# Attention unit pipeline: when each unit's q/k preparation is emitted relative to its predecessor's score blocks, guards and masks

A Trainium2 kernel in Tile, reviewed for correctness before it was run.

## The reference

~~~python
import jax, jax.numpy as jnp
from jax import lax
import numpy as np
D_MODEL = 1024
BATCH = 1
SEQ = 1024
DEPTH = 1
CHUNK = 64
LEFT_CHUNKS = 8
BAND = (LEFT_CHUNKS + 1) * CHUNK
Q_BLOCK = 128
MLA_HEADS = 8
MLA_Q_RANK = 256
MLA_KV_RANK = 128
MLA_NOPE = 64
MLA_ROPE = 32
MLA_QK = MLA_NOPE + MLA_ROPE
MLA_V = 64
ROPE_THETA = 10000.0
CA_HEADS = 8
CA_HEAD_DIM = 64
REL_CLIP = 128
D_MIX = MLA_HEADS * MLA_V + CA_HEADS * CA_HEAD_DIM
D_IN = MLA_Q_RANK + MLA_KV_RANK + MLA_ROPE + 3 * CA_HEADS * CA_HEAD_DIM
D_FF = 2816
CONV_WIDTH = 3
N_MOD = 6
EPS = 1e-6
NEG_INF = -1e30
kernel_name = "hybrid_mla_chunkband_convffn_adaln"
def rmsnorm(x, g):
    xf = x.astype(jnp.float32)
    y = xf * lax.rsqrt(jnp.mean(xf * xf, axis=-1, keepdims=True) + EPS)
    return (y * g.astype(jnp.float32)).astype(x.dtype)
def modulate(h, shift, scale):
    return h * (1 + scale[:, None, :]) + shift[:, None, :]
def rope(x, positions):
    half = x.shape[-1] // 2
    inv = jnp.power(ROPE_THETA, -jnp.arange(half, dtype=jnp.float32) / half)
    ang = positions.astype(jnp.float32)[..., None] * inv
    cos = jnp.cos(ang)[:, :, None, :]
    sin = jnp.sin(ang)[:, :, None, :]
    xf = x.astype(jnp.float32)
    x1, x2 = xf[..., :half], xf[..., half:]
    out = jnp.concatenate([x1 * cos - x2 * sin, x2 * cos + x1 * sin], axis=-1)
    return out.astype(x.dtype)
def mla_attention(q, k, v):
    B, S, H, Dq = q.shape
    nqb = S // Q_BLOCK
    scale = Dq ** -0.5
    key_chunk = jnp.arange(S) // CHUNK
    qb = q.reshape(B, nqb, Q_BLOCK, H, Dq).swapaxes(0, 1)
    def block(args):
        qi, i = args
        s = jnp.einsum('bqhd,bkhd->bhqk', qi, k,
                       preferred_element_type=jnp.float32) * scale
        q_chunk = (i * Q_BLOCK + jnp.arange(Q_BLOCK)) // CHUNK
        mask = key_chunk[None, :] <= q_chunk[:, None]
        s = jnp.where(mask[None, None], s, NEG_INF)
        p = jax.nn.softmax(s, axis=-1).astype(v.dtype)
        return jnp.einsum('bhqk,bkhd->bqhd', p, v)
    o = lax.map(block, (qb, jnp.arange(nqb)))
    return o.swapaxes(0, 1).reshape(B, S, H * v.shape[-1])
def chunk_attention(q, k, v, rel_bias):
    B, S, H, D = q.shape
    nc = S // CHUNK
    pad = LEFT_CHUNKS * CHUNK
    scale = D ** -0.5
    k_pad = jnp.pad(k, ((0, 0), (pad, 0), (0, 0), (0, 0)))
    v_pad = jnp.pad(v, ((0, 0), (pad, 0), (0, 0), (0, 0)))
    qi = jnp.arange(CHUNK)
    kj = jnp.arange(BAND)
    rel = (pad + qi[:, None]) - kj[None, :]
    bias = rel_bias[:, jnp.clip(rel, -REL_CLIP, REL_CLIP) + REL_CLIP].astype(jnp.float32)
    qc = q.reshape(B, nc, CHUNK, H, D).swapaxes(0, 1)
    def one_chunk(args):
        qch, ci = args
        kb = lax.dynamic_slice_in_dim(k_pad, ci * CHUNK, BAND, axis=1)
        vb = lax.dynamic_slice_in_dim(v_pad, ci * CHUNK, BAND, axis=1)
        s = jnp.einsum('bqhd,bkhd->bhqk', qch, kb,
                       preferred_element_type=jnp.float32) * scale + bias[None]
        valid = kj >= (LEFT_CHUNKS - ci) * CHUNK
        s = jnp.where(valid[None, None, None, :], s, NEG_INF)
        p = jax.nn.softmax(s, axis=-1).astype(vb.dtype)
        return jnp.einsum('bhqk,bkhd->bqhd', p, vb)
    o = lax.map(one_chunk, (qc, jnp.arange(nc)))
    return o.swapaxes(0, 1).reshape(B, S, H * D)
def causal_dwconv(u, w, b):
    S = u.shape[1]
    up = jnp.pad(u, ((0, 0), (CONV_WIDTH - 1, 0), (0, 0)))
    out = up[:, 0:S] * w[0]
    for j in range(1, CONV_WIDTH):
        out = out + up[:, j:j + S] * w[j]
    return out + b
def setup_inputs(seed: int = 0) -> dict:
    key = jax.random.key(seed)
    ks = jax.random.split(key, 24)
    f32 = jnp.float32
    def nrm(k, shape, fan_in):
        return jax.random.normal(k, shape, f32) * (fan_in ** -0.5)
    def gain(k, shape):
        return 1.0 + 0.05 * jax.random.normal(k, shape, f32)
    L = DEPTH
    x = jax.random.normal(ks[0], (BATCH, SEQ, D_MODEL), f32)
    c = jax.random.normal(ks[1], (BATCH, D_MODEL), f32)
    offsets = jax.random.randint(ks[2], (BATCH, 1), 0, 4096, dtype=jnp.int32)
    positions = (offsets + jnp.arange(SEQ, dtype=jnp.int32)[None, :]).astype(jnp.int32)
    return {
        "x": x,
        "c": c,
        "positions": positions,
        "w_ada": nrm(ks[3], (L, D_MODEL, N_MOD * D_MODEL), D_MODEL),
        "b_ada": 0.02 * jax.random.normal(ks[4], (L, N_MOD * D_MODEL), f32),
        "g_attn_norm": gain(ks[5], (L, D_MODEL)),
        "w_in": nrm(ks[6], (L, D_MODEL, D_IN), D_MODEL),
        "g_q_latent": gain(ks[7], (L, MLA_Q_RANK)),
        "g_kv_latent": gain(ks[8], (L, MLA_KV_RANK)),
        "w_q_up": nrm(ks[9], (L, MLA_Q_RANK, MLA_HEADS * MLA_QK), MLA_Q_RANK),
        "w_kv_up": nrm(ks[10], (L, MLA_KV_RANK, MLA_HEADS * (MLA_NOPE + MLA_V)), MLA_KV_RANK),
        "g_mla_q": gain(ks[11], (L, MLA_QK)),
        "g_mla_k": gain(ks[12], (L, MLA_QK)),
        "g_ca_q": gain(ks[13], (L, CA_HEAD_DIM)),
        "g_ca_k": gain(ks[14], (L, CA_HEAD_DIM)),
        "rel_bias": 0.5 * jax.random.normal(ks[15], (L, CA_HEADS, 2 * REL_CLIP + 1), f32),
        "w_out": nrm(ks[16], (L, D_MIX, D_MODEL), D_MIX),
        "g_mlp_norm": gain(ks[17], (L, D_MODEL)),
        "w_up": nrm(ks[18], (L, D_MODEL, 2 * D_FF), D_MODEL),
        "conv_w": nrm(ks[19], (L, CONV_WIDTH, 2 * D_FF), CONV_WIDTH),
        "conv_b": 0.02 * jax.random.normal(ks[20], (L, 2 * D_FF), f32),
        "w_down": nrm(ks[21], (L, D_FF, D_MODEL), D_FF),
    }
def reference(x, c, positions, w_ada, b_ada, g_attn_norm, w_in, g_q_latent, g_kv_latent,
              w_q_up, w_kv_up, g_mla_q, g_mla_k, g_ca_q, g_ca_k, rel_bias, w_out,
              g_mlp_norm, w_up, conv_w, conv_b, w_down):
    B, S, _ = x.shape
    split_pts = [MLA_Q_RANK, MLA_Q_RANK + MLA_KV_RANK, MLA_Q_RANK + MLA_KV_RANK + MLA_ROPE]
    for l in range(DEPTH):
        mod = jnp.dot(jax.nn.silu(c), w_ada[l]) + b_ada[l]
        sh_a, sc_a, g_a, sh_m, sc_m, g_m = jnp.split(mod, N_MOD, axis=-1)
        h = modulate(rmsnorm(x, g_attn_norm[l]), sh_a, sc_a)
        proj = jnp.dot(h, w_in[l])
        q_lat, kv_lat, k_rope, ca_qkv = jnp.split(proj, split_pts, axis=-1)
        q = jnp.dot(rmsnorm(q_lat, g_q_latent[l]), w_q_up[l]).reshape(B, S, MLA_HEADS, MLA_QK)
        kv = jnp.dot(rmsnorm(kv_lat, g_kv_latent[l]), w_kv_up[l]).reshape(B, S, MLA_HEADS, MLA_NOPE + MLA_V)
        k_nope, v = kv[..., :MLA_NOPE], kv[..., MLA_NOPE:]
        k = jnp.concatenate(
            [k_nope, jnp.broadcast_to(k_rope[:, :, None, :], (B, S, MLA_HEADS, MLA_ROPE))], axis=-1)
        q = rmsnorm(q, g_mla_q[l])
        k = rmsnorm(k, g_mla_k[l])
        q = jnp.concatenate([q[..., :MLA_NOPE], rope(q[..., MLA_NOPE:], positions)], axis=-1)
        k = jnp.concatenate([k[..., :MLA_NOPE], rope(k[..., MLA_NOPE:], positions)], axis=-1)
        o_mla = mla_attention(q, k, v)
        ca = ca_qkv.reshape(B, S, 3, CA_HEADS, CA_HEAD_DIM)
        cq = rmsnorm(ca[:, :, 0], g_ca_q[l])
        ck = rmsnorm(ca[:, :, 1], g_ca_k[l])
        cv = ca[:, :, 2]
        o_ca = chunk_attention(cq, ck, cv, rel_bias[l])
        mixed = jnp.dot(jnp.concatenate([o_mla, o_ca], axis=-1), w_out[l])
        x = x + g_a[:, None, :] * mixed
        h = modulate(rmsnorm(x, g_mlp_norm[l]), sh_m, sc_m)
        u = causal_dwconv(jnp.dot(h, w_up[l]), conv_w[l], conv_b[l])
        gate, val = jnp.split(u, 2, axis=-1)
        x = x + g_m[:, None, :] * jnp.dot(jax.nn.silu(gate) * val, w_down[l])
    return x
_drawn_inputs = setup_inputs
def setup_inputs(seed=0):
    import zlib
    import numpy as np
    out = dict(_drawn_inputs(seed))
    spreads = {}
    factors = {'g_attn_norm': 8.0,
     'g_q_latent': 8.0,
     'g_kv_latent': 5.771,
     'g_mla_q': 8.0,
     'g_mla_k': 8.0,
     'g_ca_q': 8.0,
     'g_ca_k': 8.0,
     'conv_b': 18.254,
     'g_mlp_norm': 6.295}
    for name, (base, spread) in spreads.items():
        noise = np.random.default_rng([zlib.crc32(name.encode()), seed]).standard_normal(out[name].shape)
        drawn = base * np.exp(spread * noise) if base else spread * noise
        out[name] = __import__('jax').numpy.asarray(drawn.astype(out[name].dtype))
    for name, factor in factors.items():
        out[name] = (out[name] * factor).astype(out[name].dtype)
    return out
~~~

## The kernel before

This version produced NaN or inf:

~~~text
NonfiniteError: dt.float32@tc00_1_7_1650_set:[[512, 128], [1, 128]]_acted has 1 nonfinite elements, 0.006103515625%
~~~

Parts that the change does not touch are left out, as marked.

~~~python
import math
from contextlib import ExitStack
import numpy as np
import concourse.bacc as bacc
import concourse.bass as bass
import concourse.tile as tile
from concourse import mybir
from concourse.bass_utils import run_bass_kernel_spmd
from concourse.masks import make_identity
F32 = mybir.dt.float32
F32R = mybir.dt.float32r
F16 = mybir.dt.float16
BF16 = mybir.dt.bfloat16
I32 = mybir.dt.int32
AF = mybir.ActivationFunctionType
ALU = mybir.AluOpType
AX = mybir.AxisListType
PSUM = bass.MemoryType.PSUM
MUL, ADD, SUB, MIN, MAX = ALU.mult, ALU.add, ALU.subtract, ALU.min, ALU.max
P = 128
D = 1024
S = 1024
NT = S // P
ND = D // P
FF = 2816
NF = FF // P
EPS = 1e-6
BIG = 1e30
QR, KVR, ROPE, NOPE, VD = 256, 128, 32, 64, 64
QK = NOPE + ROPE
HD = 64
NM = QR + KVR + ROPE
GRP = 2
GSTEP, LAG = 2, 4
DEPTH = 2
OFF_S, OFF_V = 400, 200
TB = 1
HI_ON, HL_BUFS = "pa", 3
PSCALE, VSCALE = 2.0 ** 4, 2.0 ** 14
R_CA, R_MLA = 1.35, 0.45
C_C, C_GA, C_GM, C_B, C_GQL, C_GKL = 0, 8, 16, 24, 72, 74
C_CAQ, C_CAK, C_MQ, C_MK = 75, 76, 77, 78
C_INV, C_RQ, C_RK = 79, 95, 127
C_RB = 159
C_CV = 167
NC_PACK = C_CV + 44 * 4
TWO_PI = 2.0 * math.pi
MAGIC = 12582912.0
def _grid(x, q):
    return round(x / q) * q
def layer_kernel(ctx, tc, I, out):
# ... lines 52 to 66 left out
    cst = ctx.enter_context(tc.tile_pool(name="cst", bufs=1))
    dram = ctx.enter_context(tc.tile_pool(name="dram", bufs=1, space=bass.MemoryType.DRAM))
    oT_d = dram.tile([ND, P, S], F32, name="oT_d")
    part_d = dram.tile([NT, P, D], F32, name="part_d")
    ga_d = dram.tile([P, D], F32, name="ga_d")
    x1_d = dram.tile([NT, P, D], F32, name="x1_d")
    g_d = dram.tile([NF, P, S], F32, name="g_d")
    pk = cst.tile([P, NC_PACK], F32, name="pk")
    sp.dma_start(pk[:], I["pack"])
    pos_i = cst.tile([P, NT], I32, name="pos_i")
    sp.dma_start(pos_i[:], I["pos"])
    ident = cst.tile([P, P], F32, name="ident")
    make_identity(nc, ident)
    ones = cst.tile([P, P], F32, name="ones")
    pool.memset(ones[:], 1.0)
    nhalf = cst.tile([P, 1], F32, name="nhalf")
    pool.memset(nhalf[:], -0.5)
    nlps = cst.tile([P, 1], F32, name="nlps")
    pool.memset(nlps[:], -math.log(PSCALE))
    modT = cst.tile([P, 4, ND], F32, name="modT")
    cs = cst.tile([P, ND], F32, name="cs")
    act.activation(cs[:], pk[:, C_C:C_C + ND], AF.Silu)
    gk_ca = cst.tile([P, 1], F32, name="gk_ca")
    dve.scalar_tensor_tensor(gk_ca[:], pk[:, C_CAQ:C_CAQ + 1], -(HD ** -0.5),
                             pk[:, C_CAK:C_CAK + 1], op0=MUL, op1=MUL)
    gk_m = cst.tile([P, 1], F32, name="gk_m")
# ... lines 93 to 99 left out
    right = tc.tile_pool(name="hw", bufs=1, side="right")
    hw = right.__enter__()
    att_pg = tc.tile_pool(name="apg", bufs=1, side="left")
    apg = att_pg.__enter__()
    tabq = apg.tile([P, NT, 64], F32, name="tabq")
    tabk = apg.tile([P, NT, 64], F32, name="tabk")
    kr = apg.tile([P, NT, ROPE], F32, name="kr")
    ssr = cst.tile([P, NT], F32, name="ssr")
    psA = tc.tile_pool(name="psA", bufs=1, space=PSUM)
    ps = psA.__enter__()
    startp = tc.tile_pool(name="start", bufs=1, side="left")
    st = startp.__enter__()
    def rtile(name, shape=(P, 512), dt=F32):
        return apg.tile(list(shape), dt, name=name, tag="R", bufs=4)
    def qtile(name):
        return apg.tile([P, 512], F32, name=name, tag="sq", bufs=2)
    def atile(name):
        return apg.tile([P, 256], F32, name=name, tag="A", bufs=3)
    def pgtile(shape, dt, name):
        return apg.tile(shape, dt, name=name, tag="pg", bufs=6)
# ... lines 120 to 136 left out
    def load_w(name, src, ncol, he="a", ssw=None):
        tiles = []
        for k in range(ND):
            if ncol <= 256:
                w = hw.tile([P, 2, 256], F32R, name=f"{name}s{k}", tag="ws", bufs=16)
                hi, lo = w[:, 0, :ncol], w[:, 1, :ncol]
            else:
                wh = hw.tile([P, 512], F32R, name=f"{name}h{k}", tag="ws", bufs=16)
                wl = hw.tile([P, 512], F32R, name=f"{name}l{k}", tag="ws", bufs=16)
                hi, lo = wh[:, :ncol], wl[:, :ncol]
            for c0 in range(0, ncol, 256):
                c = slice(c0, min(c0 + 256, ncol))
                raw = hw.tile([P, 256], F32, name=f"{name}r{k}_{c0}", tag="wr", bufs=3)
# ... lines 150 to 155 left out
                lo_of("p", lo[:, c], rw, hi[:, c])
            tiles.append((hi, lo))
        return tiles
    xs = []
    ssx = cst.tile([P, NT], F32, name="ssx")
    rx = cst.tile([P, NT], F32, name="rx")
    for t in range(NT):
        xt = pgtile([P, D], F32, f"x{t}") if t < 4 else st.tile([P, D], F32, name=f"x{t}", tag="x", bufs=4)
        sp.dma_start(xt[:], I["x"][t * P:(t + 1) * P, :])
        xs.append(xt)
    wada = []
    def load_ada(d):
        for i in range(2):
            w = st.tile([P, D], F32, name=f"adaw_{d}_{i}", tag="wa", bufs=5)
            sp.dma_start(w[:], I["w_ada_a"][d, i])
            wada.append(w)
    csb = st.tile([P, D], F32, name="csb")
    sp.dma_start(csb[:], I["c_rep"])
    act.activation(csb[:], csb[:], AF.Silu)
    bsc = st.tile([P, ND], F32, name="bsc")
    dve.tensor_scalar(bsc[:], pk[:, C_B + 8:C_B + 16], 1.0, None, op0=ADD)
    load_ada(0)
    for t in range(NT):
        xt = xs[t]
        junk = st.tile([P, D], mybir.dt.bfloat16, name=f"xj{t}", tag="hv", bufs=2)
# ... lines 181 to 183 left out
    def rope_tables():
        buf = [st.tile([P, 4, NT, 16], F32, name=f"rt{i}") for i in range(6)]
# ... lines 186 to 206 left out
        pf = cst.tile([P, NT], F32, name="pf")
# ... lines 208 to 241 left out
    def mod_transpose(src, k, h, row, pspool, psum_tag, pb, hpool, tag, tmp, nbuf, heng, leng):
        pt = pspool.tile([P, 512], F32, name=f"ht_ps{row}_{k}_{h}", tag=psum_tag, bufs=pb)
        for j in range(4):
            pe.transpose(pt[:, j * P:(j + 1) * P], src(j), ident[:])
        pg = hpool.tile([P, 2, 512], F32R, name=f"hT{row}_{k}_{h}", tag=tag, bufs=nbuf)
        a, b = modT[:, row, k:k + 1], modT[:, row + 1, k:k + 1]
        v = tmp.tile([P, 512], F32, name=f"hv{row}_{k}_{h}", tag="hv", bufs=2)
# ... lines 249 to 257 left out
    qk0s = ps.tile([P, 1024], F32, name="qk0_s", tag="S", bufs=1)
    qk0t = [ps.tile([P, 512], F32, name=f"qk0_{i}", tag="ST", bufs=2) for i in range(2)]
    qk0 = [qk0s[:, :512], qk0s[:, 512:], qk0t[0][:], qk0t[1][:]]
    for d in range(ND):
        if d + 1 < ND:
            load_ada(d + 1)
        tmp = cst.tile([P, 1], F32, name=f"adat{d}", tag="adat", bufs=2)
# ... lines 265 to 268 left out
        for h in range(2):
            hT[d, h] = mod_transpose(lambda j: xs[4 * h + j][:, d * P:(d + 1) * P], d, h, 0, ps, ("T", "pv")[h], 1,
                                     hw, "hT", st, 16, "ap"[h], "pv"[h])
        for t in range(NT):
# ... lines 273 to 278 left out
    att = tc.tile_pool(name="att", bufs=1, side="left", reuse_waits="tile")
    at = att.__enter__()
    vscale = {}
    def pow2_scale(nm, ssw, b2, n, fac):
        t = cst.tile([P, 3, ND], F32, name=f"vs{nm}")
        dve.tensor_tensor(t[:, 0, :n], ssw, b2, op=MUL)
        pt = ps.tile([P, 512], F32, name=f"vsp{nm}", tag="mm", bufs=2)
# ... lines 286 to 289 left out
        ab = cst.tile([P, 2], F32, name=f"vab{nm}")
# ... lines 291 to 297 left out
    hb = cst.tile([P, ND], F32, name="hb")
    dve.tensor_tensor(hb[:], modT[:, 1, :], modT[:, 1, :], op=MUL)
    hb2 = cst.tile([P, ND], F32, name="hb2")
    dve.tensor_tensor(hb2[:], modT[:, 0, :], modT[:, 0, :], op=MUL)
    dve.scalar_tensor_tensor(hb[:], hb[:], 1.0 / D, hb2[:], op0=MUL, op1=ADD)
    gb2 = cst.tile([P, 1], F32, name="gb2")
    dve.tensor_tensor(gb2[:], pk[:, C_GKL:C_GKL + 1], pk[:, C_GKL:C_GKL + 1], op=MUL)
    def qk_norm(src_psum, nm, qn, j0):
# ... lines 306 to 309 left out
        ss = cst.tile([P, 8], F32, name=f"ss{nm}", tag="ss", bufs=4)
        r = cst.tile([P, 8], F32, name=f"r{nm}", tag="rr", bufs=4)
# ... lines 312 to 323 left out
    def f_qk(p):
# ... lines 325 to 327 left out
        for t in range(0, NT, 2):
            pt = ps.tile([P, 512], F32, name=f"ipq{p}_{t}", tag="mm", bufs=2)
            yield from proj2(pt, t, w, 256)
            qk_norm(pt[:], f"{p}_{t}", qns[p, t // 4], t % 4)
    def v_tile(pl, name, tag, bufs):
        v = pl.tile([P, 4, 2, 3, 64], F16, name=name, tag=tag, bufs=bufs)
# ... lines 334 to 341 left out
    def f_v(pp):
        ssw = cst.tile([P, ND], F32, name=f"ssw{pp}")
        w = load_w(f"wv{pp}_", I["w_v"][pp], 256, ssw=ssw)
        for t in range(0, NT, 2):
# ... lines 346 to 349 left out
            pt = ps.tile([P, 512], F32, name=f"ipv{pp}_{t}", tag="mm", bufs=2)
# ... lines 351 to 361 left out
    def f_ada():
        for m in (2, 3, 4):
            for n in range(4):
# ... lines 365 to 377 left out
                pt = ps.tile([P, 512], F32, name=f"p_ada{m}_{n}", tag="mm", bufs=2)
# ... lines 379 to 407 left out
    def f_m():
        w = load_w("wm_", I["w_m"], NM)
        lat = {}
        for t in range(NT):
            h, j = divmod(t, 4)
            sl = slice(j * P, (j + 1) * P)
            pt = ps.tile([P, 512], F32, name=f"mp_{t}", tag="mm", bufs=2)
# ... lines 415 to 418 left out
            ss = cst.tile([P, 2], F32, name=f"mss_{t}", tag="ss", bufs=4)
            r = cst.tile([P, 2], F32, name=f"mr_{t}", tag="rr", bufs=4)
# ... lines 421 to 429 left out
            if j == 3:
                for b in range(3):
                    ptt = ps.tile([P, 512], F32, name=f"lt_ps{h}_{b}", tag="mm", bufs=2)
# ... lines 433 to 440 left out
    G = {}
    def g4(shape, dt, name):
        return G["4"].tile(shape, dt, name=name, tag="G4", bufs=8)
    def g3(shape, dt, name):
        return G["3"].tile(shape, dt, name=name, tag="G3", bufs=16)
    mq, mk, mv = {}, {}, {}
    def f_up(gr):
        if gr == 0:
            right.__exit__(None, None, None)
            for i in "4v3":
                G["cm" + i] = tc.tile_pool(name="gp" + i, bufs=1, side="right", reuse_waits="tile")
                G[i] = G["cm" + i].__enter__()
        wq = []
        for k in range(2):
# ... lines 455 to 458 left out
            lo_of("p", w[:, 1, :384], raw[:, :384], w[:, 0, :384])
            wq.append(w)
        raw = qtile(f"wkr{gr}")
        sp.dma_start(raw[:], I["w_kvu"][gr])
        ssw = cst.tile([P, 1], F32, name=f"sswm{gr}")
# ... lines 464 to 471 left out
        for t in range(NT):
# ... lines 473 to 478 left out
            pt = ps.tile([P, 512], F32, name=f"qu{gr}_{t}", tag="mm", bufs=2)
# ... lines 480 to 485 left out
            ss = cst.tile([P, 4], F32, name=f"uss{gr}_{t}", tag="ss", bufs=4)
            r = cst.tile([P, 4], F32, name=f"ur{gr}_{t}", tag="rr", bufs=4)
# ... lines 488 to 493 left out
            pt = ps.tile([P, 512], F32, name=f"ku{gr}_{t}", tag="mm", bufs=2)
# ... lines 495 to 503 left out
            ss = cst.tile([P, 4], F32, name=f"kss{gr}_{t}", tag="ss", bufs=4)
            r = cst.tile([P, 4], F32, name=f"kr{gr}_{t}", tag="rr", bufs=4)
# ... lines 506 to 512 left out
    def load_wo(k0, n, he, le):
        ws = []
        for k in range(k0, k0 + 4):
# ... lines 516 to 520 left out
            lo_of(le, w[:, 1], raw[:], w[:, 0])
            ws.append(w)
        return ws
    def f_oca():
        for n in range(2):
            ws = load_wo(4, n, "a", "p")
            for t in range(NT):
# ... lines 528 to 532 left out
                pt = ps.tile([P, 512], F32, name=f"oc{t}_{n}", tag="mm", bufs=2)
# ... lines 534 to 537 left out
    NK, NQ = 3, 2
    kts = [at.tile([P, 2, 512], F32R, name=f"kt{i}") for i in range(NK)]
    qts = [at.tile([P, 2, 512], F32R, name=f"qt{i}") for i in range(NQ)]
    identr = at.tile([P, P], F32R, name="identr")
    dve.tensor_copy(identr[:], ident[:])
    mk_q = at.tile([P, P], F32R, name="mk_q")
    mk_k = at.tile([P, P], F32R, name="mk_k")
# ... lines 545 to 549 left out
    mz = at.tile([P, QK + 4], F32, name="mz")
# ... lines 551 to 553 left out
    def turned(src, rows, nm):
        pt = ps.tile([P, 512], F32, name=f"{nm}_ps", tag="T", bufs=TB)
# ... lines 556 to 561 left out
    def load_bias(hd):
        rb = pk[:, C_RB + hd:C_RB + hd + 1]
        raw = at.tile([P, 256], F32, name=f"biasg{hd}", tag="br", bufs=1)[:]
        sp.dma_start(raw, I["bias"][hd])
        bg = at.tile([P, 256], F32R, name=f"bg{hd}", tag="bg", bufs=1)
        dve.tensor_scalar(bg[:], raw, rb, -1.0, op0=SUB, op1=MUL)
        pool.memset(f32(bg[0:64, 192:256]), BIG)
        raw = at.tile([P, 256], F32, name=f"biast{hd}", tag="br", bufs=1)[:]
# ... lines 570 to 572 left out
        bt = at.tile([P, 2, 256], F32R, name=f"bt{hd}", tag="bt", bufs=1)
# ... lines 574 to 576 left out
    class Unit:
# ... lines 578 to 588 left out
        def guard(u, j):
# ... lines 590 to 596 left out
            if n1:
                segs.append((512, max(lo, 4) * P - 512, n1, 1))
            q = slice(j * P, (j + 1) * P)
            rows = P if u.band else QK
            with tc.high_priority(offset=OFF_S):
                s = ps.tile([P, 1024], F32, name=f"s{u.nm}_{i}", tag="S", bufs=1)
                last = None
                for x, (c, ko, w, kh) in enumerate(segs):
                    last = pe.matmul(s[:, c:c + w], u.q[:rows, 0, q], kpages[u.nm, kh][:rows, 0, ko:ko + w],
                                     start=True, stop=True)
                if u.band:
                    bg = biases[u.hd][0]
                    w = min(n, 256)
                    pc = [(c0 + n - w, 256 - w, w)] if (n1 == 0 or n1 >= 256) else \
                        [(c0 + n - 256, 0, 128), (c0 + n - 128, 128, 128)]
                    for c, bo, w in pc:
                        last = pe.matmul(s[:, c:c + w], identr[:], bg[:, bo:bo + w], start=False, stop=True,
                                         skip_group_check=True)
                trail.append(last.ins)
                if u.band:
                    if i >= 4:
                        dve.memset(s[64:128, c0:c0 + 64], BIG)
                else:
                    dve.memset(s[0:64, c0 + n - 64:c0 + n], BIG)
                dve.tensor_reduce(mz[:, QK + j:QK + j + 1], s[:, c0:c0 + n], axis=AX.X, op=MIN)
            return sum(w / 2.4 + 12 for _, _, w, _ in segs) + (110 if u.band else 0)
        def mrow(u):
            r = u.row
            with tc.high_priority(offset=OFF_S):
                pt = turned(lambda j: mz[:, QK + j - r:QK + j + 1], r + 1, f"mr{u.nm}_{u.g}")
                act.activation(u.q[r:r + 1, u.slot], pt[r:r + 1], AF.Identity, scale=-1.0, bias=nlps[r:r + 1])
            return 4 * 110
        def st(u, x):
            b, t0, t1 = u.blocks[x]
            w = (t1 - t0 + 1) * P
            kt = u.kpage(b)
            kc = slice((b % 4) * P, (b % 4 + 1) * P)
            qc = slice((t0 - 4 * u.g) * P, (t0 - 4 * u.g) * P + w)
            nm = f"{u.nm}_{u.g}_{b}"
            r = u.row
            with tc.high_priority(offset=OFF_S):
                s = ps.tile([P, 512], F32, name=f"t{nm}", tag="ST", bufs=2)
                todo = []
                if u.band:
                    todo.append((0, w, kt[:, 0, kc], u.q[:, 0, qc]))
                    todo.append((0, w, kt[:r + 1, 1, kc], u.q[:r + 1, 1, qc]))
                    if b >= t0:
                        bt = biases[u.hd][1]
                        wb = min(256, w)
                        todo += [(0, wb, identr[:], bt[:, a, :wb]) for a in range(2)]
                    elif b + 1 >= t0:
                        bt = biases[u.hd][1]
                        todo += [(0, P, identr[:], bt[:, a, P:2 * P]) for a in range(2)]
                    if t1 == b + 4:
                        todo.append((w - P, w, mk_k[:], mk_q[:]))
                else:
                    todo.append((0, w, kt[:r + 1, 0, kc], u.q[:r + 1, 0, qc]))
                    todo.append((0, w, kt[:r, 0, kc], u.q[:r, 1, qc]))
                    todo.append((0, w, kt[:r, 1, kc], u.q[:r, 0, qc]))
                    if b >= t0:
                        todo.append((0, P, mk_k[:], mk_q[:]))
                todo.append(todo.pop(1))
                for y, (c0, c1, l, m) in enumerate(todo):
                    last = pe.matmul(s[:, c0:c1], l, m, start=(y == 0), stop=(y == len(todo) - 1))
                trail.append(last.ins)
                p = at.tile([P, 512], F32, name=f"p{nm}", tag="P", bufs=2)
                act.activation(p[:, :w], s[:, :w], AF.Exp, scale=-1.0)
                hl = at.tile([P, 2, 512], F16, name=f"hl{nm}", tag="HL", bufs=HL_BUFS)
                cnt[0] += 1
                if HI_ON[cnt[0] % len(HI_ON)] == "a":
                    act.activation(hl[:, 0, :w], s[:, :w], AF.Exp, scale=-1.0)
                else:
                    hi_of("p", hl[:, 0, :w], p[:, :w])
                dve.tensor_tensor(hl[:, 1, :w], p[:, :w], hl[:, 0, :w], op=SUB)
                u.hl[x] = hl
            return sum(max(107, (c1 - c0) / 2.4 + 12) for c0, c1, _, _ in todo)
        def val(u, x):
            b, t0, t1 = u.blocks[x]
            w = (t1 - t0 + 1) * P
            c = slice((t0 - 4 * u.g) * P, (t0 - 4 * u.g) * P + w)
            v, y = u.vst(b)
            w1, w2 = (v[:, y, a, u.odd:u.odd + 2].rearrange("p c b -> p (c b)") for a in range(2))
            hl = u.hl.pop(x)
            with tc.high_priority(offset=OFF_V):
                if x == 0:
                    u.pv = ps.tile([P, 512], F32, name=f"pv{u.nm}_{u.g}", tag="pv", bufs=1)
                end = x == len(u.blocks) - 1
                pe.matmul(u.pv[:, c], w1, hl[:, 0, :w], start=(x == 0), stop=False)
                pe.matmul(u.pv[:, c], w1, hl[:, 1, :w], start=False, stop=False)
                last = pe.matmul(u.pv[:, c], w2, hl[:, 0, :w], start=False, stop=end)
                trail.append(last.ins)
                if end:
                    ri = at.tile([P, 512], F32, name=f"ri{u.nm}_{u.g}", tag="ri", bufs=1)
                    r0, r1 = (slice(64, 128), slice(0, 64)) if u.odd else (slice(0, 64), slice(64, 128))
                    act.activation(ri[r0], u.pv[r1], AF.Ln)
                    act.activation(ri[r0], ri[r0], AF.Exp, scale=-1.0)
                    dve.scalar_tensor_tensor(ri[r0], u.pv[r0], vscale[u.vs][1][r0], ri[r0], op0=MUL, op1=MUL)
                    sp.dma_start(u.dst_d[:, u.g * 512:(u.g + 1) * 512], ri[r0])
            return 3 * (w / 2.4 + 3)
    def ca_unit(n, p, o, g):
        u = Unit(n, f"c{p}{o}", g, True, o, lambda b: (vts[p, b // 4], b % 4),
                 oT_d[4 + p][64 * o:64 * o + 64], ("c", p // 2))
        u.hd = 2 * p + o
        def prep():
            with tc.high_priority(offset=OFF_S):
                if g == 0:
                    load_bias(u.hd)
                qn = qns[p, g]
                head = lambda off: lambda j: qn[:, j, off + 64 * o:off + 64 * o + 64]
                pt = turned(head(0), 64, f"q{p}{o}_{g}")
                act.activation(u.q[0:64, 0], pt[0:64], AF.Copy)
                act.activation(u.q[64:128, 0], pt[0:64], AF.Copy)
                dve.tensor_tensor(u.q[0:64, 1], pt[0:64], f32(u.q[0:64, 0]), op=SUB)
                pt = turned(head(128), 64, f"k{p}{o}_{g}")
                gk = gk_ca[0:64]
                act.activation(u.k[0:64, 0], pt[0:64], AF.Copy, scale=gk)
                hi_of("p", u.k[0:64, 1], f32(u.k[0:64, 0]))
                dve.scalar_tensor_tensor(u.k[64:128, 0], pt[0:64], gk, f32(u.k[0:64, 0]), op0=MUL, op1=SUB)
            return 8 * 110
        u.prep = prep
        u.need = [f"qk{p}"] if p else []
        u.needv = [f"v{p // 2}"]
        return u
    def mla_unit(n, gr, hh, g):
        u = Unit(n, f"m{gr}{hh}", g, False, hh % 2,
                 lambda b: (mv[gr, b // 2], 2 * (b % 2) + hh // 2),
                 oT_d[2 * gr + hh // 2][64 * (hh % 2):64 * (hh % 2) + 64], ("m", gr))
        def prep():
            with tc.high_priority(offset=OFF_S):
                if gr == hh == g == 0:
                    pool.memset(f32(mk_k[32:33, 0:64]), 0.0)
                    pool.memset(f32(mk_k[0:1, 64:128]), BIG)
                pt = turned(lambda j: mq[gr, (4 * g + j) // 2][:, j % 2, hh, :], QK, f"mq{gr}{hh}_{g}")
                act.activation(u.q[:QK, 0], pt[:QK], AF.Copy)
                dve.tensor_tensor(u.q[:QK, 1], pt[:QK], f32(u.q[:QK, 0]), op=SUB)
                pt = turned(lambda j: mk[gr, (4 * g + j) // 2][:, j % 2, hh, :], QK, f"mk{gr}{hh}_{g}")
                if gr == 0 and hh < 2:
                    pool.memset(f32(u.k[QK:QK + 1, 0]), 1.0)
                act.activation(u.k[:QK, 0], pt[:QK], AF.Copy, scale=gk_m[:QK])
                dve.scalar_tensor_tensor(u.k[:QK, 1], pt[:QK], gk_m[:QK], f32(u.k[:QK, 0]), op0=MUL, op1=SUB)
            return 8 * 110
        u.prep = prep
        u.need = [f"up{gr}"] if g == 0 else ["up1"]
        u.needv = []
        return u
    fillers = [("v0", f_v(0)), ("qk1", f_qk(1)), ("qk2", f_qk(2)), ("v1", f_v(1)), ("qk3", f_qk(3)),
               ("m", f_m()), ("up0", f_up(0)), ("up1", f_up(1)), ("oca", f_oca())]
    done = set()
    side = [f_ada()]
    nside = [0]
    def fill_step():
        while fillers:
            key, gen = fillers[0]
            try:
                c = next(gen)
            except StopIteration:
                done.add(key)
                fillers.pop(0)
                continue
            if key not in ("v0", "up0", "up1", "oca"):
                nside[0] += c
                while nside[0] > 2000:
                    nside[0] -= 2000
                    next(side[0], None)
            return c
        return None
    def need(keys):
        for k in keys:
            while k not in done:
                fill_step()
                if not fillers:
                    break
    debt = [0.0]
    def pace(cost, ratio):
        debt[0] += cost * ratio
        while debt[0] > 0:
            c = fill_step()
            if c is None:
                debt[0] = 0.0
                return
            debt[0] -= c
    specs = [(ca_unit, p, o, g) for p in range(4) for o in range(2) for g in range(2)]
    specs += [(mla_unit, gr, hh, g) for gr in range(2) for hh in range(4) for g in range(2)]
    units = [f(n, *x) for n, (f, *x) in enumerate(specs)]
    U = len(units)
    late = []
    def ready(u):
        need(u.need)
        return u.prep()
    def value():
        u, x = late.pop(0)
        if x == 0:
            need(u.needv)
        return u.val(x)
    for _ in range(16):
        fill_step()
    ready(units[0])
    for j in range(4):
        units[0].guard(j)
    units[0].mrow()
    ready(units[1])
    for n, u in enumerate(units):
        tasks = []
        if n + 1 < U:
            v = units[n + 1]
            tasks += [lambda j=j, v=v: v.guard(j) for j in range(4)] + [v.mrow]
        if n + 2 < U:
            tasks.append(lambda v=units[n + 2]: ready(v))
        nb = len(u.blocks)
        ratio = R_CA if u.band else R_MLA
        for x in range(nb):
            cost = u.st(x)
            late.append((u, x))
            if len(late) > DEPTH:
                cost += value()
            while len(tasks) > 6 * (nb - 1 - x) // nb:
                cost += tasks.pop(0)()
            pace(cost, ratio)
    while late:
        pace(value(), R_MLA)
    need(["oca"])
    for _ in side[0]:
        pass
    wo = [load_wo(0, n, "a", "v" if n else "p") for n in range(2)]
    att.__exit__(None, None, None)
    att_pg.__exit__(None, None, None)
    psA.__exit__(None, None, None)
    G["cm3"].__exit__(None, None, None)
    G["cmv"].__exit__(None, None, None)
    gbp = tc.tile_pool(name="gB", bufs=1, side="right", reuse_waits="tile")
    gb = gbp.__enter__()
    xpool = tc.tile_pool(name="xp", bufs=1, side="left", reuse_waits="tile")
    xp = xpool.__enter__()
    psB = tc.tile_pool(name="psB", bufs=1, space=PSUM, reuse_waits="tile")
    ps2 = psB.__enter__()
    gmbc = xp.tile([P, D], F32, name="gmbc")
    hpl = tc.tile_pool(name="h2p", bufs=1, side="left", reuse_waits="tile")
    h2p = hpl.__enter__()
    tbp = tc.tile_pool(name="tb", bufs=1, side="left", reuse_waits="tile")
    tb = tbp.__enter__()
    B, v0, hpools = {}, {}, [h2p]
    def mod_T(k, h):
        pt = ps2.tile([P, 512], F32, name=f"ht_ps2_{k}_{h}", tag="hT", bufs=2)
        for j in range(4):
            pe.transpose(pt[:, j * P:(j + 1) * P], xn2[4 * h + j][:, k * P:(k + 1) * P], ident[:])
        v = tb.tile([P, 512], F32, name=f"hv2_{k}_{h}", tag="v", bufs=11)
        act.activation(v[:], pt[:], AF.Identity, scale=modT[:, 2, k:k + 1], bias=modT[:, 3, k:k + 1])
        return v
    def bpage(nm, k, v, le):
        pg = hpools[-1].tile([P, 2, 512], F32R, name=f"{nm}_{k}")
        hi_of("a", pg[:, 0], v[:])
        lo_of(le, pg[:, 1], v[:], pg[:, 0])
        B[nm, k] = pg
    ss2 = cst.tile([P, NT], F32, name="ss2")
    r2 = cst.tile([P, NT], F32, name="r2")
    xn2 = {}
    gabc = gb.tile([P, D], F32, name="gabc")
    sp.dma_start(gabc[:], ga_d[:])
    for t in range(NT):
        lo = gb.tile([P, 4, P], F32R, name=f"ol{t}", tag="ol", bufs=3)
        hi = gb.tile([P, 4, P], F32R, name=f"oh{t}", tag="oh", bufs=3)
        sp.dma_start(f32(lo[:]), oT_d[0:4, :, t * P:(t + 1) * P].rearrange("k p t -> p k t"))
        hi_of("a", hi[:], f32(lo[:]))
        lo_of("p", lo[:], f32(lo[:]), hi[:])
        x1 = tb.tile([P, D], F32, name=f"x1_{t}", tag="x1", bufs=6)
        sp.dma_start(x1[:], I["x"][t * P:(t + 1) * P, :])
        pa = gb.tile([P, D], F32, name=f"pa{t}", tag="pa", bufs=3)
        sp.dma_start(pa[:], part_d[t])
        pt = ps2.tile([P, 1024], F32, name=f"op{t}", tag="op", bufs=3)
        for n in range(2):
            gemm3(pt[:, n * 512:(n + 1) * 512],
                  [(hi[:, k], lo[:, k], wo[n][k][:, 0], wo[n][k][:, 1]) for k in range(4)])
        dve.tensor_tensor(pa[:], pa[:], pt[:], op=ADD)
        dve.tensor_tensor(pa[:], pa[:], gabc[:], op=MUL)
        (dve if t % 2 else pool).tensor_tensor(x1[:], x1[:], pa[:], op=ADD)
        sp.dma_start(x1_d[t], x1[:])
        act.activation(pa[:], x1[:], AF.Square, accum_out=ss2[:, t:t + 1])
        rsqrt_mean(r2[:, t:t + 1], ss2[:, t:t + 1], D)
        xn2[t] = x1
        scale_pool(x1[:], x1[:], r2[:, t:t + 1])
        if t % 4 == 3:
            h = t // 4
            if h == 0:
                for k in range(ND):
                    v0[k] = mod_T(k, 0)
                    bpage("b11" if k < 4 else "b21", k % 4, v0[k], "v" if k % 2 else "p")
    gbp.__exit__(None, None, None)
    G["cm4"].__exit__(None, None, None)
    bp2 = tc.tile_pool(name="bp2", bufs=1, side="right", reuse_waits="tile")
    hpools.append(bp2.__enter__())
    for k in range(4):
        b12, b22 = mod_T(k, 1), mod_T(k + 4, 1)
        t3 = tb.tile([P, 512], F32, name=f"t3_{k}", tag="v", bufs=11)
        dve.tensor_tensor(t3[:], b22[:], b12[:], op=SUB)
        bpage("t3", k, t3, "p")
        dve.tensor_tensor(b12[:], b12[:], v0[k][:], op=SUB)
        bpage("t1", k, b12, "v")
        bpage("b22", k, b22, "p")
        dve.tensor_tensor(b22[:], b22[:], b12[:], op=SUB)
        bpage("t2", k, b22, "v")
        dve.tensor_tensor(v0[k + 4][:], v0[k + 4][:], b22[:], op=SUB)
        bpage("t4", k, v0[k + 4], "p")
    tbp.__exit__(None, None, None)
    psB.__exit__(None, None, None)
    mlp = tc.tile_pool(name="mlp", bufs=1, side="right", reuse_waits="tile")
    mp = mlp.__enter__()
    psC = tc.tile_pool(name="psC", bufs=1, space=PSUM, reuse_waits="tile")
    ps3 = psC.__enter__()
    MB = {"raw": 3, "s": 5, "ws": 7, "c": 2, "u": 2}
    def mt(tag, shape, name, dt=F32):
        return mp.tile(list(shape), dt, name=name, tag=tag, bufs=MB[tag])
    def bank(tag, name, n=1):
        return ps3.tile([P, n * 512], F32, name=name, tag=tag, bufs=1)
    def gate_row():
        acc = mt("u", [P, D], "adacc5")
        for k in range(ND):
            w = mt("raw", [P, D], f"adaw5_{k}")
            sp.dma_start(w[:], I["w_ada"][k * P:(k + 1) * P, 5 * D:6 * D])
            if k == 0:
                dve.tensor_scalar(acc[:], w[:], cs[:, 0:1], None, op0=MUL)
            else:
                dve.scalar_tensor_tensor(acc[:], w[:], cs[:, k:k + 1], acc[:], op0=MUL, op1=ADD)
        for h in range(2):
            pt = bank("G", f"p_gm{h}")
            gate_bcast(pt[:], acc[:, h * 512:(h + 1) * 512], 5 * D + h * 512, 512, lambda n: mt("s", [P, 512], n))
            act.activation(gmbc[:, h * 512:(h + 1) * 512], pt[:], AF.Copy)
    def split(src, nm):
        w = mt("ws", [P, 2, 512], nm, F32R)
        hi_of("a", w[:, 0], src)
        lo_of("p", w[:, 1], src, w[:, 0])
        return w
    def product(pt, w, b):
        for k in range(4):
            sh, sl = w[:, 0, k * P:(k + 1) * P], w[:, 1, k * P:(k + 1) * P]
            pg = B[b, k]
            pe.matmul(pt, sh, pg[:, 0], start=(k == 0), stop=False)
            pe.matmul(pt, sh, pg[:, 1], start=False, stop=False)
            pe.matmul(pt, sl, pg[:, 0], start=False, stop=(k == 3))
    def conv(c, ch):
        cv = C_CV + 4 * ch
        u = mt("u", [P, S], f"u{ch}")
        act.activation(u[:], c, AF.Identity, scale=pk[:, cv + 2:cv + 3], bias=pk[:, cv + 3:cv + 4])
        dve.scalar_tensor_tensor(u[:, 1:], c[:, :S - 1], pk[:, cv + 1:cv + 2], u[:, 1:], op0=MUL, op1=ADD)
        dve.scalar_tensor_tensor(u[:, 2:], c[:, :S - 2], pk[:, cv:cv + 1], u[:, 2:], op0=MUL, op1=ADD)
        return u
    def ff_tile(j):
        raw = []
        for i in range(2):
            r = mt("raw", [P, D], f"wu{i}_{j}")
            sp.dma_start(r[:], I["w_up"][i * NF + j].rearrange("p k m -> p (k m)"))
            raw.append(r)
        a11, a12, a21, a22 = raw[0][:, :512], raw[0][:, 512:], raw[1][:, :512], raw[1][:, 512:]
        p1, p5, p6 = (bank(n, f"{n}_{j}") for n in ("p1", "p5", "p6"))
        p27, p34 = bank("p27", f"p27_{j}", 2), bank("p34", f"p34_{j}", 2)
        c = mt("c", [P, 7, 512], f"c{j}")
        product(p1[:], split(a11, f"wa{j}"), "b11")
        act.activation(c[:, 0], p1[:], AF.Copy)
        product(p27[:, :512], split(a12, f"wb{j}"), "b21")
        t3 = mt("s", [P, 512], f"ws3_{j}")
        dve.tensor_tensor(t3[:], a11, a21, op=SUB)
        product(p27[:, 512:], split(t3[:], f"wc{j}"), "t3")
        dve.tensor_tensor(a21, a21, a22, op=ADD)
        dve.tensor_tensor(a11, a21, a11, op=SUB)
        product(p6[:], split(a11, f"wd_{j}"), "t2")
        dve.tensor_tensor(c[:, 6], c[:, 0], p6[:], op=ADD)
        dve.tensor_tensor(c[:, 0::5][:, 0:2], c[:, 0::6][:, 0:2], p27[:].rearrange("p (a b) -> p a b", a=2), op=ADD)
        product(p5[:], split(a21, f"we{j}"), "t1")
        dve.tensor_tensor(c[:, 3:5], c[:, 5:7], p5[:].unsqueeze(1).to_broadcast([P, 2, 512]), op=ADD)
        product(p34[:, 512:], split(a22, f"wf{j}"), "t4")
        dve.tensor_tensor(a12, a12, a11, op=SUB)
        product(p34[:, :512], split(a12, f"wg{j}"), "b22")
        dve.tensor_tensor(c[:, 1:3], c[:, 4:6], p34[:].rearrange("p (a b) -> p a b", a=2), op=ADD)
        cg = c[:, 0:2].rearrange("p a b -> p (a b)")
        cv = c[:, 2:4].rearrange("p a b -> p (a b)")
        ug, uv = conv(cg, j), conv(cv, NF + j)
        act.activation(ug[:], ug[:], AF.Silu)
        dve.tensor_tensor(ug[:], ug[:], uv[:], op=MUL)
        sp.dma_start(g_d[j], ug[:])
    for j in range(NF):
        ff_tile(j)
        if j == 2:
            gate_row()
    for h in range(2):
        wide = [bank(n, f"dn{n}_{h}", 2) for n in ("p27", "p34")]
        pts = [[w[:, :512], w[:, 512:]] for w in wide]
        for x in (("p1", "p6"), ("p5", "G")):
            pts.append([bank(n, f"dn{n}_{h}")[:] for n in x])
        for j in range(NF):
            raw = mt("raw", [P, D], f"wd{h}_{j}")
            sp.dma_start(raw[:], I["w_down"][j * P:(j + 1) * P, :])
            dve.tensor_tensor(raw[:], raw[:], gmbc[:], op=MUL)
            w = [split(raw[:, n * 512:(n + 1) * 512], f"wds{h}_{j}{n}") for n in range(2)]
            gr = mt("s", [P, 512], f"gr{h}_{j}")
            sp.dma_start(gr[:], g_d[j][:, h * 512:(h + 1) * 512])
            g = mt("ws", [P, 2, 512], f"g{h}_{j}", F32R)
            hi_of("a", g[:, 0], gr[:])
            lo_of("v", g[:, 1], gr[:], g[:, 0])
            for t in range(4):
                sh, sl = g[:, 0, t * P:(t + 1) * P], g[:, 1, t * P:(t + 1) * P]
                for n in range(2):
                    pe.matmul(pts[t][n], sh, w[n][:, 0], start=(j == 0), stop=False)
                    pe.matmul(pts[t][n], sh, w[n][:, 1], start=False, stop=False)
                    pe.matmul(pts[t][n], sl, w[n][:, 0], start=False, stop=(j == NF - 1))
# ... lines 1000 to 1011 left out
def _inputs(a):
    f = lambda n: np.ascontiguousarray(a[n][0])
    def cols(v):
        return np.ascontiguousarray(v.reshape(-1, P).T)
# ... lines 1016 to 1028 left out
    pack = np.concatenate([
        cols(a["c"][0]), cols(f("g_attn_norm")), cols(f("g_mlp_norm")), cols(f("b_ada")),
        cols(f("g_q_latent")), cols(f("g_kv_latent")),
        np.tile(f("g_ca_q"), 2)[:, None], np.tile(f("g_ca_k"), 2)[:, None],
# ... lines 1033 to 1054 left out
def build(arrays):
    nc = bacc.Bacc("TRN2", target_bir_lowering=False, num_devices=1)
    I = {k: nc.dram_tensor(k, v.shape, mybir.dt.from_np(v.dtype), kind="ExternalInput").ap()
         for k, v in arrays.items()}
    out = nc.dram_tensor("out_0_dram", (S, D), F32, kind="ExternalOutput").ap()
# ... lines 1060 to 1069 left out
~~~

## The change

The change moves preparation of an attention unit (bias load, turned q and k pages) from two units ahead to one unit ahead. During unit n the side tasks become prep of unit n+1, then its four guard passes, then its guard row, spread between the score blocks of unit n. With two q tiles and three k tiles, the prep then only writes pages whose last reader has already been emitted. The other engine work, pacing and fillers stay as they were.

~~~diff
--- before.py
+++ after.py
@@ -793,16 +793,13 @@
     ready(units[0])
     for j in range(4):
         units[0].guard(j)
     units[0].mrow()
-    ready(units[1])
     for n, u in enumerate(units):
         tasks = []
         if n + 1 < U:
             v = units[n + 1]
-            tasks += [lambda j=j, v=v: v.guard(j) for j in range(4)] + [v.mrow]
-        if n + 2 < U:
-            tasks.append(lambda v=units[n + 2]: ready(v))
+            tasks += [lambda v=v: ready(v)] + [lambda j=j, v=v: v.guard(j) for j in range(4)] + [v.mrow]
         nb = len(u.blocks)
         ratio = R_CA if u.band else R_MLA
         for x in range(nb):
             cost = u.st(x)
~~~

## The check

The check is the build for the chip, then a run in the instruction-level simulator with its race detector on. The run must end, and the outputs must be finite and agree with the reference within bounds. The ways it can end:

A. it passes
B. a data race: two accesses to the same memory (SBUF, PSUM or DRAM) that nothing orders, a PSUM bank conflict among them
C. a semaphore race: a wait that different increments can meet, or an increment or clear that is not ordered with a wait and can change what the wait sees
D. deadlock or hang: instructions wait on each other for ever, whether the build finds the cycle, the simulator stops, or the run times out
E. NaN or inf turns up in an output or on the way
F. wrong values: finite, but they differ from the reference by more than the check allows
G. a read of memory that was never written or still holds another tile's data, or an access out of bounds
H. the build refuses the kernel: no space, an operand or instruction that the hardware rules do not allow, or a check of the builder such as low-precision accumulation
I. the chip stops the program with an error

## The review, before the run

**Why the earlier version overflowed.** The pop rule is `while len(tasks) > 6 * (nb - 1 - x) // nb`. With `nb = 8`, x=6 gives 6*1//8 = 0, so every task is emitted before `st(7)`. The old last task for unit 1 was `ready(units[3])`. Assuming the left-out `Unit` picks pages as n % NQ and n % NK, that rewrites `qts[1]` and `kts[0]` while unit 1 still owes block 7. Block `tc00_1_7` then mixes a foreign q with unit 1's guard, which matches the reported name.

**q and k pages now.** Prep of n+1 writes `qts[(n+1)%2]`, last read by unit n-1, whose `st` calls are all emitted. It writes `kts[(n+1)%3]`, while unit n reads at most pages n-1 and n. Guards of n+1 read pages n and n+1. Safe.

**Guard row and `mz`.** Guards, then `mrow`, stay in order and precede unit n+1's first `st`; at x = nb-1 the bound is 0. Safe.

**Bias tiles (`bg`, `bt`, `br`, all bufs=1).** In a g=1 unit, `load_bias(hd+1)` is emitted after `st(0)`, while blocks b=4..7 still read the old `bt`. The new `bt` waits for the old tile's release. Those score matmuls do not depend on the new `bt`, so there is no cycle. All readers of the old `bg` are emitted earlier. The old order had the same shape and built.

**PSUM.** S takes 2 banks, ST 2, T 1, pv 1 and mm 2, eight in all, unchanged. For `pv`, the Trainium skill's "PSUM — Partial Sum Buffer" says a first matmul clears the written-bits of the whole bank, so later columns overwrite.

**`f_oca` reading `oT_d`.** Unit 15's last value step is emitted at unit 16, x=1. `ready(units[17])` needs `up1` at x=0, and the step that finishes `up1` can start `oca`. t=4 is the first tile needing unit 15. How far the pacing has driven `oca` by then is not counted here.

**Mask tile `mk_k`: least trust.** One tile serves both attention kinds. Band blocks use it under `if t1 == b + 4`. MLA uses it for diagonal blocks. The switch sits in the prep of unit 16:
`pool.memset(f32(mk_k[32:33, 0:64]), 0.0)` and `pool.memset(f32(mk_k[0:1, 64:128]), BIG)`.
The initial fill is left out, but clearing row 32, keys 0:64, only makes sense if that row is the band's left-edge mask.

Unit 15 is the last band unit (p=3, o=1, g=1), with blocks b=0..7. For b=0..3, t1 = b+4, so all four need the band mask. The new task list has six entries and x=0 gives 6*7//8 = 5, so `ready(units[16])` is emitted straight after `st(0)`. Blocks 1, 2 and 3 then read the MLA mask. Tile orders the memset faithfully before those matmuls, so no race is reported; the data are simply the wrong mask. The old order had this too, but failed earlier, at unit 1.

**Effect in numbers.** With gains near 8 on q and k, scores have a spread near 64.
- In each of three tiles, 64 second-half queries gain 64 keys that the guard excluded with `dve.memset(s[64:128, c0:c0 + 64], BIG)`. `p` is 16·exp(excess), and fp16 `hl` overflows once the excess passes ln(65504/16) ≈ 8.3. About one query in ten has its new maximum there, mostly by more than 8: about four infinities per block.
- In each tile, 64 first-half queries lose a valid chunk holding their maximum one time in nine. If the gap exceeds about 20, all fp16 weights flush to zero, the row sum is 0, and `act.activation(ri[r0], u.pv[r1], AF.Ln)` gives -inf.

Either way a non-finite value is almost certain in unit 15, well before the output comparison.

**Other checks.** The `u.k[QK:QK + 1, 0]` ones rows are set for units 16..19, covering all three k tiles. Shapes and dtypes are untouched.

Chances: A 13%, B 1%, C 1%, D 4%, E 70%, F 7%, G 2%, H 1%, I 1%.

Forecast: E

## The result

The version produced NaN or inf.

~~~text
NonfiniteError: hlc31_1_2_5914 has 7 nonfinite elements, 0.014241536458333334%
~~~

## The repair

A later version passed the same check. Against the failing version:

~~~diff
--- before.py
+++ after.py
@@ -31,19 +31,19 @@
 HD = 64
 NM = QR + KVR + ROPE
 GRP = 2
 GSTEP, LAG = 2, 4
 DEPTH = 2
 OFF_S, OFF_V = 400, 200
 TB = 1
 HI_ON, HL_BUFS = "pa", 3
 PSCALE, VSCALE = 2.0 ** 4, 2.0 ** 14
-R_CA, R_MLA = 1.35, 0.45
+R_CA, R_MLA = 1.17, 0.42
 C_C, C_GA, C_GM, C_B, C_GQL, C_GKL = 0, 8, 16, 24, 72, 74
 C_CAQ, C_CAK, C_MQ, C_MK = 75, 76, 77, 78
 C_INV, C_RQ, C_RK = 79, 95, 127
 C_RB = 159
 C_CV = 167
 NC_PACK = C_CV + 44 * 4
 TWO_PI = 2.0 * math.pi
 MAGIC = 12582912.0
 def _grid(x, q):
@@ -578,18 +578,19 @@
         def __init__(u, n, nm, g, band, odd, vst, dst_d, vs):
             u.n, u.nm, u.g, u.band, u.odd, u.vst, u.dst_d, u.vs = n, nm, g, band, odd, vst, dst_d, vs
             u.q = qts[n % NQ]
             u.k = kts[n % NK]
             kpages[nm, g] = u.k
             u.row, u.slot = (64, 1) if band else (QK, 0)
             order = [0, 1, 2, 3] if g == 0 else ([3, 4, 2, 5, 1, 6, 0, 7] if band else list(range(8)))
             u.blocks = [(b, max(b, 4 * g), min(b + 4, 4 * g + 3) if band else 4 * g + 3) for b in order]
             u.hl = {}
+            u.first = False
         def kpage(u, b):
             return kpages[u.nm, b // 4]
         def guard(u, j):
             i = 4 * u.g + j
             lo = max(0, i - 4) if u.band else 0
             n = (i - lo + 1) * P
             n0 = max(0, min(4, i + 1) - lo) * P
             n1 = n - n0
             c0 = 512 - n0 if n1 else 0
@@ -629,18 +630,21 @@
         def st(u, x):
             b, t0, t1 = u.blocks[x]
             w = (t1 - t0 + 1) * P
             kt = u.kpage(b)
             kc = slice((b % 4) * P, (b % 4 + 1) * P)
             qc = slice((t0 - 4 * u.g) * P, (t0 - 4 * u.g) * P + w)
             nm = f"{u.nm}_{u.g}_{b}"
             r = u.row
             with tc.high_priority(offset=OFF_S):
+                if u.first and x == 0:
+                    pool.memset(f32(mk_k[32:33, 0:64]), 0.0)
+                    pool.memset(f32(mk_k[0:1, 64:128]), BIG)
                 s = ps.tile([P, 512], F32, name=f"t{nm}", tag="ST", bufs=2)
                 todo = []
                 if u.band:
                     todo.append((0, w, kt[:, 0, kc], u.q[:, 0, qc]))
                     todo.append((0, w, kt[:r + 1, 1, kc], u.q[:r + 1, 1, qc]))
                     if b >= t0:
                         bt = biases[u.hd][1]
                         wb = min(256, w)
                         todo += [(0, wb, identr[:], bt[:, a, :wb]) for a in range(2)]
@@ -717,42 +721,43 @@
         u.need = [f"qk{p}"] if p else []
         u.needv = [f"v{p // 2}"]
         return u
     def mla_unit(n, gr, hh, g):
         u = Unit(n, f"m{gr}{hh}", g, False, hh % 2,
                  lambda b: (mv[gr, b // 2], 2 * (b % 2) + hh // 2),
                  oT_d[2 * gr + hh // 2][64 * (hh % 2):64 * (hh % 2) + 64], ("m", gr))
         def prep():
             with tc.high_priority(offset=OFF_S):
-                if gr == hh == g == 0:
-                    pool.memset(f32(mk_k[32:33, 0:64]), 0.0)
-                    pool.memset(f32(mk_k[0:1, 64:128]), BIG)
                 pt = turned(lambda j: mq[gr, (4 * g + j) // 2][:, j % 2, hh, :], QK, f"mq{gr}{hh}_{g}")
                 act.activation(u.q[:QK, 0], pt[:QK], AF.Copy)
                 dve.tensor_tensor(u.q[:QK, 1], pt[:QK], f32(u.q[:QK, 0]), op=SUB)
                 pt = turned(lambda j: mk[gr, (4 * g + j) // 2][:, j % 2, hh, :], QK, f"mk{gr}{hh}_{g}")
                 if gr == 0 and hh < 2:
                     pool.memset(f32(u.k[QK:QK + 1, 0]), 1.0)
                 act.activation(u.k[:QK, 0], pt[:QK], AF.Copy, scale=gk_m[:QK])
                 dve.scalar_tensor_tensor(u.k[:QK, 1], pt[:QK], gk_m[:QK], f32(u.k[:QK, 0]), op0=MUL, op1=SUB)
             return 8 * 110
         u.prep = prep
-        u.need = [f"up{gr}"] if g == 0 else ["up1"]
+        u.first = gr == hh == g == 0
+        u.need = [f"up{gr}"]
         u.needv = []
         return u
     fillers = [("v0", f_v(0)), ("qk1", f_qk(1)), ("qk2", f_qk(2)), ("v1", f_v(1)), ("qk3", f_qk(3)),
                ("m", f_m()), ("up0", f_up(0)), ("up1", f_up(1)), ("oca", f_oca())]
     done = set()
     side = [f_ada()]
     nside = [0]
+    ca_done = []
     def fill_step():
         while fillers:
             key, gen = fillers[0]
+            if key == "oca" and not ca_done:
+                return None
             try:
                 c = next(gen)
             except StopIteration:
                 done.add(key)
                 fillers.pop(0)
                 continue
             if key not in ("v0", "up0", "up1", "oca"):
                 nside[0] += c
                 while nside[0] > 2000:
@@ -800,18 +805,20 @@
             v = units[n + 1]
             tasks += [lambda v=v: ready(v)] + [lambda j=j, v=v: v.guard(j) for j in range(4)] + [v.mrow]
         nb = len(u.blocks)
         ratio = R_CA if u.band else R_MLA
         for x in range(nb):
             cost = u.st(x)
             late.append((u, x))
             if len(late) > DEPTH:
                 cost += value()
+            if not late[0][0].band:
+                ca_done.append(1)
             while len(tasks) > 6 * (nb - 1 - x) // nb:
                 cost += tasks.pop(0)()
             pace(cost, ratio)
     while late:
         pace(value(), R_MLA)
     need(["oca"])
     for _ in side[0]:
         pass
     wo = [load_wo(0, n, "a", "v" if n else "p") for n in range(2)]
~~~

## Which parts matter

Each of these was run through the same check:

- the repair without its part at lines 40 to 40 (from `R_CA, R_MLA = 1.35, 0.45`) of the failing version: passed the check
- the repair without its part at lines 750 to 809 (from `try:`) of the failing version: passed the check
- the repair without its part at lines 739 to 739 (from `u.need = [f"up{gr}"] if g == 0 else ["up1"]`) of the failing version: produced NaN or inf ("NonfiniteError: dt.float32@tm00_0_0_5836_set:[[512, 128], [1, 512]]_acted has 1 nonfinite elements, 0.00152587890625%")
- only the part of the repair at lines 40 to 40 (from `R_CA, R_MLA = 1.35, 0.45`) of the failing version: produced NaN or inf, as before
- only the part of the repair at lines 587 to 587 (from `def kpage(u, b):`) of the failing version: produced NaN or inf, as before
- only the part of the repair at lines 739 to 739 (from `u.need = [f"up{gr}"] if g == 0 else ["up1"]`) of the failing version: produced NaN or inf, as before

## Why

**The fault.** One tile, `mk_k`, serves two masks. Band units add `mk_k` × `mk_q` under `if t1 == b + 4`. MLA units add it for diagonal blocks. The switch from one to the other sits in the preparation of the first MLA unit:

`pool.memset(f32(mk_k[32:33, 0:64]), 0.0)`
`pool.memset(f32(mk_k[0:1, 64:128]), BIG)`

Preparation runs one unit ahead. `specs` holds 4·2·2 = 16 band units, so unit 15 is `c31`, g=1, and unit 16 is the first MLA unit. During unit 15 the task list has six entries with `ready(units[16])` first. At x=0 the bound is 6·7//8 = 5, so one task is popped and the memsets are emitted after `st(0)` and before `st(1)`.

**The order of events.** The repair prints the block order of a g=1 band unit: `[3, 4, 2, 5, 1, 6, 0, 7]`.
- x=0 is b=3. There t1 = 7 = b+4, so it needs the edge mask, but it is emitted before the memsets.
- x=1 is b=4. There t1 = 7, not 8, so no edge mask is used.
- x=2 is b=2. There t0=4, t1=6 = b+4 and w=384. It is the first block to read the switched mask, and `hlc31_1_2` is its tile.

**The arithmetic.** The message gives 7 elements as 0.01424%, and 7/(128·384) is exactly that share, so one half of `hl` was checked. The guard excludes 64 keys for second-half queries by `dve.memset(s[64:128, c0:c0 + 64], BIG)`, but the score block no longer masks them once row 32 is cleared (the fill of `mk_k` and `mk_q` is left out, so this is inferred from the memsets). `p` is 16·exp(score − guard), and fp16 overflows once the excess passes about 8.3. The failing half should be the high one, because the low half is `p` minus the high half.

Tile ordered the memsets correctly against the matmuls around them. The emission order itself was wrong, so no race was reported.

**What removes it.** The repair deletes the memsets from `prep` and puts them in `st` under `if u.first and x == 0`. That point follows every `st` of unit 15 and precedes the first diagonal MLA block. The line `u.first = gr == hh == g == 0` arms it for unit 16. This is a cure, since each block now reads its own mask.

The run without the line 739 part decides the matter. There `u.first` stayed False, so the mask was never switched. No report came from unit 15, and the failure moved to `tm00_0_0`, the first MLA block, with 1 of 128·512 elements non-finite. So the early switch caused the reported failure, and the switch is still needed at unit 16.

None of the three parts that were run alone removed the failure. `u.first = False` is only the default, and `u.first` from line 739 has no reader without the new lines in `st`.

**What is not involved.** The repair passes without the new ratios `R_CA, R_MLA = 1.17, 0.42`. It also passes without the part at lines 750 to 809, which holds the `ca_done` gate on `oca`.

**What stays open.** The line 739 part also changes `u.need` from `["up1"]` to `[f"up{gr}"]` for g=1, and no run separates the two lines. Whether `oca` could read `oT_d` too early with the old `u.need` and no gate is not shown, since every run that had both ended in NaN or inf. Moving the two memsets into `st` with `u.first`, and nothing else, was not run. The earlier version emitted the same memsets even sooner, during unit 14, but it stopped at unit 1.

## On a chip

It would do harm on a chip. The memsets really do precede the band matmuls in dependency order, so blocks 2, 1 and 0 of unit 15 would use the wrong mask; an infinite high half makes the low half `p` minus infinity, and the value product becomes NaN. This rests on the code and its arithmetic; no chip run is shown.

## The review in hindsight

The review named the fault and the letter. The deciding step was counting the pops: "The new task list has six entries and x=0 gives 6*7//8 = 5, so `ready(units[16])` is emitted straight after `st(0)`". Together with the observation that "One tile serves both attention kinds", this placed the memsets between two readers of the same mask. Its estimate of "about four infinities per block" is of the same order as the 7 reported; the message does not test its threshold of about 8.3.

One detail was off. It took the blocks as b=0..7 in rising order and said "Blocks 1, 2 and 3 then read the MLA mask". The order is `[3, 4, 2, 5, 1, 6, 0, 7]`, so block 3 kept the right mask and blocks 2, 1 and 0 lost it. Those lines were left out above, so the order could not have been read then.

Its assumption that pages go by `n % NQ` and `n % NK` is confirmed by the repair's context lines.

## What to carry to other kernels

When a change moves where preparation is emitted in a software pipeline, list every shared constant the preparation rewrites, not only the per-unit pages. Then find the last reader of the old value in emission order at the boundary between two kinds of unit. A scheduler that orders accesses faithfully keeps a write that is emitted too early, so no race report will point at it. If a fault stops one version at an early unit, later units have not been tested by that run.
